# A change to a kernel

A Trainium2 kernel in Tile. Each change is traced through the code before it is run; then its result is given, and at the end why.

## The inputs

From the reference program:

~~~python
D_MODEL = 1024
BATCH = 1
SEQ = 512
DEPTH = 1
N_HEADS_A = 8
HEAD_DIM_A = 64
N_IDX_HEADS = 16
IDX_DIM = 64
TOPK_MAX = 256
N_HEADS_B = 8
QK_NOPE_DIM = 64
QK_ROPE_DIM = 32
V_DIM_B = 64
Q_LORA = 384
KV_LORA = 256
D_MIX = N_HEADS_A * HEAD_DIM_A + N_HEADS_B * V_DIM_B
D_FF = 2816
ROPE_THETA = 10000.0
EPS = 1e-6
Q_BLOCK = 128
PROJ_SIZES = (
    N_HEADS_A * HEAD_DIM_A,
    HEAD_DIM_A,
    HEAD_DIM_A,
    N_IDX_HEADS * IDX_DIM,
    IDX_DIM,
    N_IDX_HEADS,
    Q_LORA,
    KV_LORA,
    QK_ROPE_DIM,
)
D_PROJ = sum(PROJ_SIZES)
CTX_LEN = 256
GRID_W = 64
D_CONV = 1024
CONV_W = 3
N_Q_HEADS = 8
N_KV_HEADS = 2
HEAD_DIM = 128
GROUP = N_Q_HEADS // N_KV_HEADS
N_MOD = 9
Q_W = N_Q_HEADS * HEAD_DIM
KV_W = N_KV_HEADS * HEAD_DIM
PIECE_WIDTHS = (D_CONV, D_CONV, D_CONV, Q_W, KV_W, KV_W, 2 * D_MODEL)
D_IN = int(sum(PIECE_WIDTHS))
SPLITS = tuple(int(s) for s in np.cumsum(PIECE_WIDTHS)[:-1])
_drawn_inputs = setup_inputs
def setup_inputs(seed=0):
    out = dict(first_inputs(seed))
    for name, value in second_inputs(seed + 1).items():
        if name != "x":
            out[name + "_2"] = value
    return out
def setup_inputs(seed=0):
    import zlib
    import numpy as np
    out = dict(_drawn_inputs(seed))
    spreads = {}
    factors = {'g_q_lat': 5.279,
     'g_kv_lat': 3.717,
     'ctx_2': 8.0,
     'c_ctx_2': 3.475,
     'b_mod_2': 2.702,
     'norm1_g_2': 3.57,
     'norm3_g_2': 3.589,
     'q_norm_g_2': 8.0,
     'k_norm_g_2': 8.0}
    for name, (base, spread) in spreads.items():
        noise = np.random.default_rng([zlib.crc32(name.encode()), seed]).standard_normal(out[name].shape)
        drawn = base * np.exp(spread * noise) if base else spread * noise
        out[name] = __import__('jax').numpy.asarray(drawn.astype(out[name].dtype))
    for name, factor in factors.items():
        out[name] = (out[name] * factor).astype(out[name].dtype)
    return out
~~~

## The kernel

This version passes the check below. Parts that the changes do not touch are left out, as marked.

~~~python
import numpy as np
import concourse.bass as bass
import concourse.bacc as bacc
import concourse.tile as tile
from concourse import mybir
from concourse.bass_utils import run_bass_kernel_spmd
F32 = mybir.dt.float32
F32R = mybir.dt.float32r
AF = mybir.ActivationFunctionType
OP = mybir.AluOpType
AX = mybir.AxisListType
PS = bass.MemoryType.PSUM
D = 1024
S = 512
C = 256
KT = 8
FF = 22
EPS = 1e-6
NEG = -1e30
LOW = -3e38
GONE = -3.4e38
THETA = 10000.0
CH = 8
PARTS1 = [11, 11]
PARTS2 = [8, 7, 7]
VEC = {}
_n = 0
for _name, _w in (("g_ffn1", 8), ("g_mix", 8), ("g_ffn2", 8), ("g_final", 8), ("norm1", 8),
                  ("norm2", 8), ("norm3", 8), ("final", 8), ("b_mod", 72), ("conv0", 8),
                  ("conv1", 8), ("conv2", 8), ("q_lat", 3), ("kv_lat", 2), ("qA", 1), ("qB", 1),
                  ("kA", 1), ("kB", 1)):
    VEC[_name] = _n
    _n += _w
NVEC = _n
TABLES = ["ca", "sa", "ck", "sk", "cb", "sb", "cx", "sx"]
def tables():
    def ang(pos, dim_exp):
        inv = (THETA ** (-dim_exp)).astype(np.float32)
        return (pos.astype(np.float32)[None, :] * inv[:, None]).astype(np.float32)
    def cs(a):
        a = a.astype(np.float64)
        return np.cos(a).astype(np.float32), np.sin(a).astype(np.float32)
    pos = np.arange(S)
    a64 = ang(pos, np.arange(0, 64, 2) / 64.0)
    a32 = ang(pos, np.arange(0, 32, 2) / 32.0)
    inv = np.arange(32) / 32.0
    ax = np.concatenate([ang(pos // 64, inv), ang(pos % 64, inv)])
    k = np.concatenate([a64, a64, a32, np.zeros((48, S), np.float32)])
    out = []
    for a in (np.tile(a64, (4, 1)), k, np.tile(a32, (8, 1)), np.tile(ax, (2, 1))):
        out += list(cs(a))
    return np.ascontiguousarray(np.stack(out))
def blocks(w):
    k, f = w.shape
    return w.reshape(k // 128, 128, f // 128, 128).transpose(2, 0, 1, 3)
def pack(i):
    out = []
    n = [0]
    def add(b):
        b = b.reshape(-1, 128, 128)
        out.append(b)
        n[0] += len(b)
    def align(m):
        r = -n[0] % m
        if r:
            add(np.zeros((r, 128, 128), np.float32))
    def cols(w, idx):
        idx = np.asarray(idx)
        g = w[:, np.maximum(idx, 0)]
        if (idx < 0).any():
            g = np.where(idx >= 0, g, np.float32(0))
        return g
    def ffn(gate, up, down, parts, twice=False):
        g, u, d = blocks(gate), blocks(up), blocks(down)
        f0 = 0
        for n, p in enumerate(parts):
            f = f0
            if n == 0:
                for _ in range(2 if twice else 1):
                    add(np.stack([g[0], u[0], g[1], u[1]], 1))
                f = 2
            for f in range(f, f0 + p):
                add(g[f])
                add(u[f])
            for _ in range(2 if twice and n == len(parts) - 1 else 1):
                for m in range(KT):
                    add(d[m, f0:f0 + p])
            f0 += p
        align(CH)
    R = lambda a, m: list(range(a, a + m))
    ffn(i["w1_gate"][0], i["w1_up"][0], i["w1_down"][0], PARTS1)
    w = i["w_in"][0]
    qa, ka, va, qi, ki, wi, cq, ckv, kr = [int(v) for v in np.cumsum([0, 512, 64, 64, 1024, 64, 16, 384, 256])]
    for e in range(2):
        add(blocks(cols(w, R(ki + 32 * e, 32) + R(ka + 32 * e, 32) + R(kr + 16 * e, 16)
                        + ([-1] * 16 if e else R(wi, 16)) + R(va + 32 * e, 32))))
    def pairs(base, m):
        for p in range(m):
            for e in range(2):
                add(blocks(cols(w, sum([R(base + 64 * (4 * p + h) + 32 * e, 32) for h in range(4)], []))))
    pairs(qi, 4)
    add(blocks(w[:, cq:cq + 384]))
    add(blocks(w[:, ckv:ckv + 256]))
    wi_ = i["w_in"][0]
    def qaproj(p, e):
        add(blocks(cols(wi_, sum([R(qa + 64 * (4 * p + h) + 32 * e, 32) for h in range(4)], []))))
    qaproj(0, 0)
    w = i["w_uq"][0]
    for e in range(2):
        add(blocks(cols(w, sum([R(96 * h + 64 + 16 * e, 16) for h in range(8)], []))))
    qaproj(0, 1)
    wkv = i["w_ukv"][0]
    d = blocks(i["w_out"][0])
    def mla(p):
        add(blocks(cols(w, R(96 * 2 * p, 64) + R(96 * (2 * p + 1), 64))))
        add(blocks(cols(wkv, R(128 * 2 * p, 64) + R(128 * (2 * p + 1), 64))))
        if p % 2 == 0:
            align(2)
            add(blocks(cols(wkv, sum([R(128 * (2 * p + h) + 64, 64) for h in range(4)], []))).transpose(1, 0, 2, 3))
    def wout(h, m):
        add(d[m, 4 * h:4 * h + 4])
    for t in ORDER1:
        {"mla": mla, "wout": wout, "qa": qaproj}[t[1]](*t[2:])
    align(CH)
    ffn(i["w2_gate"][0], i["w2_up"][0], i["w2_down"][0], PARTS1)
    w = i["ffn1_w_in_2"][0]
    ffn(w[:, :2816], w[:, 2816:], i["ffn1_w_out_2"][0], PARTS2, True)
    w = i["w_in_2"][0]
    q0, k0, v0, g0 = 3072, 4096, 4352, 4608
    def half(base, e):
        return sum([R(base + 128 * h + 64 * a + 32 * e, 32) for h in range(2) for a in range(2)], [])
    for _ in range(2):
        for e in range(2):
            add(blocks(cols(w, half(k0, e))))
        add(blocks(w[:, v0:v0 + 256]).transpose(1, 0, 2, 3))
    wb = blocks(w)
    for what, m, e in ORDER2:
        if what == "conv":
            add(wb[(8, 16, 0)[e] + m])
        else:
            add(blocks(cols(w, half(q0 + 256 * m, e))))
    bc, ba = blocks(i["w_branch_conv_2"][0]), blocks(i["w_branch_attn_2"][0])
    gt = g0 // 128
    for m in range(KT):
        add(wb[gt + m])
        add(bc[m])
        add(wb[gt + 8 + m])
        add(ba[m])
    add(blocks(i["w_out_2"][0]))
    w = i["ffn2_w_in_2"][0]
    ffn(w[:, :2816], w[:, 2816:], i["ffn2_w_out_2"][0], PARTS1)
    align(CH)
    a = np.concatenate(out)
    return np.ascontiguousarray(a.reshape(-1, CH, 128, 128).transpose(0, 2, 1, 3)).reshape(-1, 128, CH * 128)
ORDER1 = [(-1, "mla", 0), (-1, "qa", 1, 0), (-1, "qa", 1, 1), (0, "mla", 1), (1, "mla", 2), (2, "mla", 3)]
ORDER1 += [(10 + _m, "wout", 1, _m) for _m in range(8)] + [(99, "wout", 0, _m) for _m in range(8)]
ORDER2 = [("q", _p, _e) for _p in range(4) for _e in range(2)] + [("conv", _m, _e) for _m in range(8) for _e in range(3)]
def host(i):
    f = lambda a: np.asarray(a)
    i = {k: f(v) for k, v in i.items()}
    col = lambda a: a.reshape(-1, 128).T
    vec = np.zeros((128, NVEC), np.float32)
    def put(name, a):
        a = np.asarray(a)
        vec[:, VEC[name]:VEC[name] + a.shape[1]] = a
    for name, key in (("g_ffn1", "g_ffn1"), ("g_mix", "g_mix"), ("g_ffn2", "g_ffn2"), ("norm1", "norm1_g_2"),
                      ("norm2", "norm2_g_2"), ("norm3", "norm3_g_2"), ("b_mod", "b_mod_2"),
                      ("q_lat", "g_q_lat"), ("kv_lat", "g_kv_lat")):
        put(name, col(i[key][0]))
    put("g_final", col(i["g_final"]))
    put("final", col(i["final_g_2"]))
    for j in range(3):
        put(f"conv{j}", col(i["conv_w_2"][0, j]))
    for n in "qk":
        g = i[f"{n}_norm_g_2"][0].reshape(2, 2, 32)
        for e, c in ((0, "A"), (1, "B")):
            put(n + c, np.tile(g[:, e].reshape(64), 2)[:, None])
    return {
        "xT": np.ascontiguousarray(i["x"][0].T).reshape(KT, 128, S),
        "ctxT": np.ascontiguousarray(i["ctx_2"][0].T.reshape(4, 2, 128, C).transpose(0, 2, 1, 3)).reshape(4, 128, 2 * C),
        "W": pack(i),
        "wmod": np.ascontiguousarray(i["w_mod_2"][0].T.reshape(72, 128, 2, 512).transpose(0, 2, 1, 3)),
        "cc": np.ascontiguousarray(np.broadcast_to(
            np.stack([i["c_2"][0], i["c_ctx_2"]]).reshape(2, 2, 1, 512), (2, 2, 128, 512))),
        "vec": vec,
        "tab": tables(),
    }
def build(nc, tc, a, o, stop=None):
    from contextlib import ExitStack
    with ExitStack() as es:
        pool = lambda name, bufs, **kw: es.enter_context(tc.tile_pool(name=name, bufs=bufs, **kw))
        P = dict(c=pool("consts", 1), sm=pool("small", 6), w=pool("weights", 3), a=pool("attn", 24),
                 s=pool("slots", 58), p=pool("psum", 8, space=PS),
                 d=pool("dram", 8, space=bass.MemoryType.DRAM))
        with tc.manual_schedule(engines={mybir.EngineType.PE, mybir.EngineType.SP}):
            body(nc, tc, a, o, P, stop)
def body(nc, tc, a, o, P, stop):
    V, A, G, T, Y = nc.vector, nc.scalar, nc.gpsimd, nc.tensor, nc.sync
    cp = P["c"]
    def f32(t):
        return t.bitcast(F32)
    def slot(name, dt=F32):
        return P["s"].tile([128, 512], dt, name=name, tag="s")
    def aslot(name, dt=F32):
        return P["a"].tile([128, 512], dt, name=name, tag="a")
    def psum(name):
        return P["p"].tile([128, 512], F32, name=name, tag="p")
    def small(name, w=1):
        return P["sm"].tile([128, w], F32, name=name)
    st = {"n": 0, "lo": V}
    nch = a["W"].shape[0]
    def dma(dst, src):
        Y.dma_start(dst, src)
    raw, conv_ = {}, {}
    def parts(c):
        n = 2 if c == 0 else 1
        return [slice(i * CH * 128 // n, (i + 1) * CH * 128 // n) for i in range(n)]
    def wload(c):
        if c < nch:
            raw[c] = P["w"].tile([128, CH * 128], F32, name="wraw")
            for r in parts(c):
                dma(raw[c][:, r], a["W"][c][:, r])
    def wsplit(c):
        if c < nch:
            w = raw.pop(c)
            hi = P["w"].tile([128, CH * 128], F32R, name="whi")
            lo = P["w"].tile([128, CH * 128], F32R, name="wlo")
            for r in parts(c):
                A.activation(hi[:, r], w[:, r], AF.Copy)
                st["lo"].tensor_tensor(lo[:, r], w[:, r], f32(hi[:, r]), op=OP.subtract)
            conv_[c] = hi, lo
    def take(n):
        got = []
        for _ in range(n):
            b = st["n"]
            st["n"] += 1
            if b % CH == 0:
                c = b // CH
                conv_.pop(c - 1, None)
                wload(c + 3)
                for i in {0: (0, 1), 1: (2, 3)}.get(c, (c + 2,)):
                    wsplit(i)
            j = b % CH
            got.append(tuple(t[:, 128 * j:128 * j + 128] for t in conv_[b // CH]))
        return got
    def take_wide(n):
        b = st["n"]
        assert b % n == 0 and CH % n == 0
        take(n)
        j = b % CH
        return tuple(t[:, 128 * j:128 * (j + n)] for t in conv_[b // CH])
    def align(n):
        st["n"] += -st["n"] % n
    def mm1(p, w, act, first, last):
        (wh, wl), (h, l) = w, act
        T.matmul(p, wh, h, start=first, stop=False)
        T.matmul(p, wh, l, start=False, stop=False)
        T.matmul(p, wl, h, start=False, stop=last)
    def mm(p, ws, acts):
        n = len(acts)
        for k in range(n):
            mm1(p, ws[k], acts[k], k == 0, k == n - 1)
    def split(src, alloc=slot, lo=None, n=512, name="sp"):
        h = alloc(name + "h", F32R)
        l = alloc(name + "l", F32R)
        A.activation(h[:, :n], src, AF.Copy)
        (lo or V).tensor_tensor(l[:, :n], src, f32(h[:, :n]), op=OP.subtract)
        return h, l
    vec = cp.tile([128, NVEC], F32, name="vec")
    vc = lambda name, k=0: vec[:, VEC[name] + k:VEC[name] + k + 1]
    vcs = lambda name, w=8: vec[:, VEC[name]:VEC[name] + w]
    ones = cp.tile([128, 1], F32, name="ones")
    V.memset(ones, 1.0)
    A.activation(cp.tile([128, 1], F32, name="silu_table"), ones, AF.Silu)
    x = [slot("x")]
    dma(x[0], a["xT"][0])
    dma(vec, a["vec"])
    wload(0)
    def x_load(k):
        if k < KT:
            x.append(slot("x"))
            dma(x[k], a["xT"][k])
    x_load(1)
    wload(1)
    ident = cp.tile([128, 128], F32, name="ident")
    V.memset(ident, 1.0)
    G.affine_select(out=ident, in_=ident, pattern=[[1, 128]], compare_op=OP.is_equal, fill=0.0, base=0,
                    channel_multiplier=-1)
    identr = cp.tile([128, 128], F32R, name="identr")
    V.tensor_copy(identr, ident)
    half2 = cp.tile([128, 2], F32, name="half2")
    V.memset(half2, 0.0)
    for e in range(2):
        V.memset(half2[64 * e:64 * e + 64, e:e + 1], 1.0)
    mhalf = cp.tile([128, 8], F32, name="mhalf")
    G.memset(mhalf, -0.5)
    cmf = cp.tile([128, 128], F32, name="cmf")
    G.memset(cmf, 0.0)
    G.affine_select(out=cmf, in_=cmf, pattern=[[-1, 128]], compare_op=OP.is_ge, fill=NEG, base=0,
                    channel_multiplier=1)
    cmask = cp.tile([128, 128], F32R, name="cmask")
    V.tensor_copy(cmask, cmf)
    def colsum(sq, n, rhs=None):
        rhs = ones if rhs is None else rhs
        w = rhs.shape[-1]
        p = psum("ss")
        for j in range(n // 128):
            T.matmul(p[:, w * j:w * j + w], sq[:, 128 * j:128 * j + 128], rhs, start=True, stop=True)
        return p[:, :w * n // 128]
    def rstd(src, inv, post=None, base=None):
        w = src.shape[-1]
        v = small("var", 8)[:, :w]
        if base is None:
            V.tensor_scalar(v, src, inv, EPS, op0=OP.mult, op1=OP.add)
        else:
            V.scalar_tensor_tensor(v, src, inv, base, op0=OP.mult, op1=OP.add)
        y = small("rstd", 8)[:, :w]
        G.tensor_tensor(y, v, mhalf[:, :w], op=OP.pow)
        if post is not None:
            V.tensor_scalar(y, y, post, None, op0=OP.mult)
        return y
    def bcast(y, n, per=1, name="rb", alloc=slot, first=None):
        p = psum("bc")
        if per > 1:
            w = y.shape[-1]
            wide = alloc("wide")
            V.tensor_copy(wide[:, :n].rearrange("p (c d) -> p c d", c=w), y.unsqueeze(2).to_broadcast([128, w, n // w]))
        for j in range(n // 128):
            l = wide[:, 128 * j:128 * j + 128] if per > 1 else y[:, j:j + 1].to_broadcast([128, 128])
            T.matmul(p[:, 128 * j:128 * j + 128], l, ident, start=True, stop=True)
        if first is not None:
            V.tensor_tensor(first, first, p[:, :n], op=OP.mult)
        rb = alloc(name)
        A.activation(rb[:, :n], p[:, :n], AF.Copy)
        return rb
    pending, fresh = [], []
    def tick():
        for g in list(pending):
            if next(g, "end") == "end":
                pending.remove(g)
        pending.extend(fresh)
        fresh.clear()
    def later(g):
        next(g)
        fresh.append(g)
    def drain(until=lambda: not pending and not fresh):
        while not until():
            tick()
    class Squares:
        def __init__(self):
            self.acc = None
        def add(self, t, scale=None, eng=None, last=False):
            s = slot("sq")[:, :t.shape[-1]]
            if scale is None:
                A.activation(s, t, AF.Square)
            else:
                A.activation(s, t, AF.Square, scale=scale)
            if last:
                self.last = s
            elif self.acc is None:
                self.acc = s
            else:
                (eng or G).tensor_tensor(self.acc, self.acc, s, op=OP.add)
        def early(self, inv=1.0, eps=0.0):
            self.base = small("base", 4)
            V.tensor_scalar(self.base, colsum(self.acc, 512), inv, eps, op0=OP.mult, op1=OP.add)
    def gsplit1(t, gain):
        h = slot("xh", F32R)
        l = slot("xl", F32R)
        A.activation(h, t, AF.Identity, scale=gain)
        V.scalar_tensor_tensor(l, t, gain, f32(h), op0=OP.mult, op1=OP.subtract)
        return h, l
    def silu_mul(pg, pu, rb, n=512):
        s = slot("silu")[:, :n]
        if rb is not None:
            g = slot("gate")[:, :n]
            V.tensor_tensor(g, pg, rb, op=OP.mult)
            A.activation(s, g, AF.Silu)
            V.tensor_tensor(g, pu, rb, op=OP.mult)
            G.tensor_tensor(s, s, g, op=OP.mult)
        else:
            A.activation(s, pg, AF.Silu)
            V.tensor_tensor(s, pu, s, op=OP.mult)
        return s
    wm = {"n": 0}
    macc = {e: cp.tile([128, 2, w], F32, name=f"macc{e}") for e, w in ((0, 72), (1, 40))}
    def mod_side(n):
        cc = {}
        def f():
# ... lines 390 to 395 left out
            for _ in range(n):
# ... lines 397 to 401 left out
                dma(t, a["wmod"][c, h])
                for e in range(2 if c < 40 else 1):
                    j = slot("junk")
                    V.scalar_tensor_tensor(j, t, 1.0, cc[e, h], op0=OP.mult, op1=OP.mult,
                                           accum_out=macc[e][:, h, c:c + 1])
        return f
    def mod_end():
        out = []
        for e, w in ((0, 72), (1, 40)):
            m = cp.tile([128, w], F32, name=f"mod{e}")
            V.tensor_tensor(m, macc[e][:, 0, :], macc[e][:, 1, :], op=OP.add)
            V.tensor_tensor(m, m, vcs("b_mod", w), op=OP.add)
            out.append(m)
        return out
    def ffn(acts, rb, parts, down, side=None, post=None):
        for n, p in enumerate(parts):
            hs = []
            def emit(pg, pu):
                hs.append(split(silu_mul(pg, pu, rb), alloc=aslot if len(hs) < 11 else slot, lo=G, name="ff"))
                if side:
                    side()
            f0 = 0
            if n == 0:
                ps = [psum("pk") for _ in range(4)]
                for k in range(KT):
                    act = acts(k) if callable(acts) else acts[k]
                    ws = take(4)
                    for q in range(4):
# ... lines 430 to 437 left out
            for f in range(f0, p):
                pg, pu = psum("pg"), psum("pu")
                mm(pg, take(8), acts)
                if n == 0 and f == f0:
                    if rb is not None:
                        rb = rb.bc()
                    emit(*ps[:2])
                mm(pu, take(8), acts)
                if n == 0 and f == f0:
                    emit(*ps[2:])
                emit(pg, pu)
            for m in range(KT):
                pd = psum("pd")
                mm(pd, take(p), hs)
                down(m, pd)
                if post and n == len(parts) - 1:
                    post(m)
                if side:
# ... lines 456 to 458 left out
        def __init__(self, f):
            self.f, self.got = f, []
        def __call__(self, k):
            return self.f(k)
    class Rms:
        def __init__(self, sq, n=512, inv=1.0 / D, post=None, alloc=slot):
            self.sq, self.n, self.inv, self.post, self.alloc = sq, n, inv, post, alloc
        def ss(self):
            self.y = rstd(colsum(self.sq.acc, self.n), self.inv, self.post)
        def bc(self):
            return bcast(self.y, self.n, alloc=self.alloc)[:, :self.n]
    def finish(ts):
        for k in range(KT):
            dma(o[k], ts[k])
    def down_half(m, pd):
        V.scalar_tensor_tensor(x[m], pd, 0.5, x[m], op0=OP.mult, op1=OP.add)
    class Next:
        def __init__(self, gain, keep=None):
            self.gain, self.acts, self.sq, self.keep = gain, [], Squares(), keep
        def __call__(self, m):
            self.acts.append(gsplit1(x[m], vc(self.gain, m)))
            self.sq.add(x[m], eng=V if m == KT - 1 else G)
            self.rms = Rms(self.sq)
            if self.keep is not None:
                dma(self.keep[m], x[m])
    def start_k(k):
        r = gsplit1(x[k], vc("g_ffn1", k))
        x_load(k + 2)
        if k == 0:
            wload(2)
        sq0.add(x[k])
        return r
    sq0 = Squares()
    dx1 = P["d"].tile([KT, 128, 512], F32, name="dx1", tag="dx")
# ... lines 493 to 499 left out
    def table(name):
        if name not in tab:
            t = slot("t" + name)
            dma(t, a["tab"][TABLES.index(name)])
            tab[name] = t
        return tab[name]
    def project(tiles, acts, name="pj"):
        tick()
        p = psum(name)
        mm(p, take(tiles), acts)
        return p
    def rope(pA, pB, c, s, eng=None):
        eng = eng or G
        t = [aslot("rp") for _ in range(4)]
        V.tensor_tensor(t[0], pA, c, op=OP.mult)
        V.tensor_tensor(t[1], pB, s, op=OP.mult)
        eng.tensor_tensor(t[0], t[0], t[1], op=OP.subtract)
        V.tensor_tensor(t[2], pA, s, op=OP.mult)
        V.tensor_tensor(t[3], pB, c, op=OP.mult)
        eng.tensor_tensor(t[2], t[2], t[3], op=OP.add)
        return t[0], t[2]
    def rsplit(ab, n=512, lo=G):
        return [split(t, alloc=aslot, n=n, lo=lo, name="rs") for t in ab]
    def spill(ab, n=512):
        d = P["d"].tile([4, 128, n], F32, name="spill", tag=f"d{n}")
        for r in range(2):
            for e in range(2):
                dma(d[2 * e + r], f32(ab[r][e][:, :n]))
        return d
# ... lines 529 to 537 left out
    def kstack(r0):
        h = slot("ksh", F32R)
        l = slot("ksl", F32R)
        for r in range(2):
            dma(f32(h[64 * r:64 * r + 64]), dk[0][0:2, r0:r0 + 32, :])
        dma(f32(l[:64]), dk[0][2:4, r0:r0 + 32, :])
        return h, l
    ki, ka = [], []
    krs = slot("krs", F32R)
    def k_side():
        r = rsplit(rope(*pk, ckr, skr, V), lo=V)
        yield
        dk.append(spill(r))
        yield
        ki.extend(kstack(0))
        ka.extend(kstack(32))
        for r, c in enumerate((0, 2, 0)):
            dma(f32(krs[32 * r:32 * r + 32]), dk[0][c:c + 2, 64:80, :])
    vah = slot("vah", F32R).rearrange("p (j e d) -> p j e d", j=4, e=2)
    val = slot("val", F32R).rearrange("p (j e d) -> p j e d", j=4, e=2)
    wi = cp.tile([128, 4, 16], F32, name="wi")
# ... lines 559 to 575 left out
    def stacks(d, hs):
        out = []
        for h in hs:
            t = slot("qs", F32R)
            dma(f32(t), d[:, 32 * h:32 * h + 32, :])
            out.append(t)
        return out
    def stack_logits(p, q, k, j, last=True):
        n = 128 * (j + 1)
        T.matmul(p[:, :n], q[:, 128 * j:128 * j + 128], k[0][:, :n], start=True, stop=False)
        T.matmul(p[:, :n], q[:64, 128 * j:128 * j + 128], k[1][:64, :n], start=False, stop=last)
# ... lines 587 to 595 left out
    def index(pr, hs):
        drain(lambda: pr in qst)
        for h in hs:
            for j in range(1, 4):
                n = 128 * (j + 1)
                p = psum("pi")
                stack_logits(p, qst[pr][h], ki, j)
                r = aslot("relu")
                A.activation(r[:, :n], p[:, :n], AF.Relu)
                V.scalar_tensor_tensor(score[j][:, :n], r[:, :n], wi[:, j, 4 * pr + h:4 * pr + h + 1],
                                       score[j][:, :n], op0=OP.mult, op1=OP.add)
    def q_side(key, ab, store=qst, wait=1):
        r = rsplit(ab, lo=V)
        yield
        d = spill(r)
        for _ in range(wait):
            yield
        store[key] = stacks(d, range(4))
# ... lines 614 to 618 left out
    for pr in range(1, 4):
        p = [project(8, acts)]
        if pr > 2:
            index(*heads.pop(0))
        p.append(project(8, acts))
        later(q_side(pr, rope(*p, car, sar, V)))
        if pr > 1:
            index(*heads.pop(0))
    def latent_raw(n, idx):
        raw, sq = [], Squares()
        for i in range(n):
            p = project(8, acts)
            t = slot("lat")
            V.tensor_tensor(t, p, rb, op=OP.mult)
            sq.add(t)
            raw.append(t)
            for _ in range(idx.pop(0) if idx else 0):
                index(*heads.pop(0))
        return raw, sq
    class Latent:
        def __init__(self, raw, sq, gain, inv, post=None):
            self.raw, self.gain = raw, gain
            self.rms = Rms(sq, 512, inv, post)
        def acts(self):
            r = self.rms.bc()
            out = []
            for m, t in enumerate(self.raw):
                V.scalar_tensor_tensor(t, t, vc(self.gain, m), r, op0=OP.mult, op1=OP.mult)
                out.append(split(t, lo=G, name="lt"))
            return out
    def topk():
        for r in range(16):
            for j in range(1, 4):
                n = 128 * (j + 1)
                m8 = P["sm"].tile([128, 8], F32, name="m8")
                V.max(m8, score[j][:, :n])
                V.match_replace(out=score[j][:, :n], in_to_replace=m8, in_values=score[j][:, :n],
                                imm_value=GONE)
                yield
    lq = Latent(*latent_raw(3, [1, 2, 2]), "q_lat", 1.0 / 384, 96.0 ** -0.5)
    raw0, sq0 = latent_raw(1, [])
    lq.rms.ss()
    lkv = project(8, acts)
    raw0.append(slot("lat"))
    V.tensor_tensor(raw0[1], lkv, rb, op=OP.mult)
    sq0.add(raw0[1])
    lkv = Latent(raw0, sq0, "kv_lat", 1.0 / 256)
    for t in (car, sar):
        V.tensor_scalar(t, t, 0.125, None, op0=OP.mult)
    qas, qap = {}, []
    def qa_proj(pr, e):
        qap.append(project(8, acts))
        if e:
            later(q_side(pr, rope(*qap, car, sar), qas, 5))
            qap.clear()
    qn = lq.acts()
    tcb, tsb = table("cb"), table("sb")
    qa_proj(0, 0)
    lkv.rms.ss()
    p = project(3, qn), project(3, qn)
    dpe = []
    def pe_side():
        r = rsplit(rope(*p, tcb, tsb, V), lo=V)
        yield
        dpe.append(spill(r))
        yield
    later(pe_side())
    kvn = lkv.acts()
    qa_proj(0, 1)
    PC = (slice(0, 128), slice(0, 256), slice(128, 512), slice(0, 512))
    PT = (0, 1, 0, 2)
    def soft(qk, mask):
        pt = [psum("pS") for _ in range(3)]
        Pt = [aslot("P") for _ in range(3)]
        ps = [pt[PT[j]][:, PC[j]] for j in range(4)]
        Ps = [Pt[PT[j]][:, PC[j]] for j in range(4)]
        ssum = small("ssum", 4)
        nm = small("nm", 4)
        for js in ((0, 2), (1,), (3,)):
            for j in js:
                qk(ps[j], j)
                mask(ps[j], j)
            for j in js:
                V.tensor_reduce(nm[:, j:j + 1], ps[j], axis=AX.X, op=OP.max, negate=True)
                A.activation(Ps[j], ps[j], AF.Exp, bias=nm[:, j:j + 1], accum_out=ssum[:, j:j + 1])
        def norm():
            ri = small("ri", 4)
            V.reciprocal(ri, ssum)
            for j in range(4):
                G.tensor_scalar(Ps[j], Ps[j], ri[:, j:j + 1], 1.0, op0=OP.mult, op1=OP.mult)
        return Ps, norm
    def trans(Ps):
        out = {}
        for kbs in ((0,), (1, 3), (2,)):
            pt = psum("pT")
            w = 0
            where = {}
            for kb in kbs:
                where[kb] = slice(w, w + 512 - 128 * kb)
                for j in range(kb, 4):
                    T.transpose(pt[:, w:w + 128], Ps[j][:, 128 * kb:128 * kb + 128], ident)
                    w += 128
            th = aslot("Th", F32R)
            tl = aslot("Tl", F32R)
            A.activation(th[:, :w], pt[:, :w], AF.Copy)
            V.tensor_tensor(tl[:, :w], pt[:, :w], f32(th[:, :w]), op=OP.subtract)
            for kb in kbs:
                out[kb] = th[:, where[kb]], tl[:, where[kb]]
        return out
    def pv(tr, vpad):
        po = psum("pO")
        for kb in (0, 1, 3, 2):
            vh, vl = vpad(kb)
            q0 = 128 * kb
            h, l = tr[kb]
            T.matmul(po[:, q0:], vh, h, start=kb == 0, stop=False, skip_group_check=True)
            T.matmul(po[:, q0:], vl, h, start=False, stop=False, skip_group_check=True)
            T.matmul(po[:, q0:], vh, l, start=False, stop=kb == 2, skip_group_check=True)
        return po
    def dmask(p, j):
        T.matmul(p, identr, masks[j][:, :128 * (j + 1)] if j else cmask, start=False, stop=True)
    def mmask(p, j):
        T.matmul(p[:, 128 * j:128 * j + 128], identr, cmask, start=False, stop=True)
    outs, mouts = [], []
    def out_half(lst, e, po):
        if e == 0:
            lst.append((slot("oh", F32R), slot("ol", F32R)))
        h, l = lst[-1]
        r = slice(64 * e, 64 * e + 64)
        A.activation(h[r], po[r], AF.Copy)
        V.tensor_tensor(l[r], po[r], f32(h[r]), op=OP.subtract)
    def dsa(h):
        drain(lambda: h // 4 in qas)
        q = qas[h // 4][h % 4]
        Ps, norm = soft(lambda p, j: stack_logits(p, q, ka, j, last=False), dmask)
        def rest(tr):
            out_half(outs, h % 2, pv(tr, lambda kb: tuple(t[:, kb].rearrange("p e d -> p (e d)")
                                                          for t in (vah, val))))
        return norm, lambda: trans(Ps), rest
    mp = {}
    def mla_proj(pr):
        pq = project(3, qn)
        pk = project(2, kvn)
        qnope = split(pq, name="qn")
        knope = split(pk, name="kn")
        if pr % 2 == 0:
            align(2)
            ws = [take_wide(2), take_wide(2)]
            vs = []
            for b in range(2):
                pw = psum("pv")
                for i in range(2):
                    t0, c = 256 * b + 128 * i, slice(256 * i, 256 * i + 256)
                    for k in range(2):
                        h, l = (t[:, t0:t0 + 128] for t in kvn[k])
                        wh, wl = ws[k]
                        T.matmul(pw[:, c], h, wh, start=k == 0, stop=False)
                        T.matmul(pw[:, c], l, wh, start=False, stop=False)
                        T.matmul(pw[:, c], h, wl, start=False, stop=k == 1)
                vs.append(split(pw, name="v"))
            mp["v"] = vs
        v = [[t[:, 256 * (kb % 2) + 128 * (pr % 2):256 * (kb % 2) + 128 * (pr % 2) + 128]
              for t in mp["v"][kb // 2]] for kb in range(4)]
        mp[pr] = qnope, knope, v
        if dpe:
            qpe_load(pr)
    qpes = {}
    def qpe_load(pr):
        if pr in qpes:
            return
        qpes[pr] = []
        for e in range(2):
            t = slot("qpe", F32R)
            hh = 16 * (2 * pr + e)
            for r, c in enumerate((0, 0, 2)):
                dma(f32(t[32 * r:32 * r + 32]), dpe[0][c:c + 2, hh:hh + 16, :])
            qpes[pr].append(t)
    def mla(hd):
        (qh, ql), (kh, kl), v = mp[hd // 2]
        drain(lambda: dpe)
        qpe_load(hd // 2)
        qpe = qpes[hd // 2]
        e = hd % 2
        r = slice(64 * e, 64 * e + 64)
        def qk(p, j):
            n = 128 * (j + 1)
            c = slice(128 * j, 128 * j + 128)
            T.matmul(p, qh[r, c], kh[r, :n], start=True, stop=False)
            T.matmul(p, ql[r, c], kh[r, :n], start=False, stop=False)
            T.matmul(p, qh[r, c], kl[r, :n], start=False, stop=False)
            T.matmul(p, qpe[e][:96, c], krs[:96, :n], start=False, stop=False)
        Ps, norm = soft(qk, mmask)
        def rest(tr):
            out_half(mouts, e, pv(tr, lambda kb: v[kb]))
        return norm, lambda: trans(Ps), rest
    nx = Next("g_ffn2")
    def wout(h, m):
        if h == 1:
            x[m] = slot("x")
            dma(x[m], dx1[m])
        pd = psum("pd")
        mm(pd, take(4), (outs, mouts)[h])
        V.tensor_tensor(x[m], pd, x[m], op=OP.add)
        if h == 0:
            nx(m)
    order = list(ORDER1)
    def fill(i):
        while order and order[0][0] <= i:
            t = order.pop(0)
            {"mla": mla_proj, "wout": wout, "qa": qa_proj}[t[1]](*t[2:])
    fill(-1)
    trs, rests, prev = {}, {}, None
    for i in range(18):
        if i == 8:
            for _ in topk():
                pass
            masks = {}
            for j in range(1, 4):
                n = 128 * (j + 1)
                masks[j] = slot("mask", F32R)
                V.tensor_scalar(masks[j][:, :n], score[j][:, :n], -3.3e38, NEG, op0=OP.is_gt, op1=OP.mult)
        if i < 16:
            norm, tf, rests[i] = mla(i) if i < 8 else dsa(i - 8)
            norm()
        fill(i)
        if i > 0 and prev:
            trs[i - 1] = prev()
        prev = tf if i < 16 else None
        if i > 1:
            rests.pop(i - 2)(trs.pop(i - 2))
        if i == 5:
            st["lo"] = V
    fill(99)
    align(CH)
    if stop == 2:
        return finish(x)
    st["lo"] = V
    md = {}
    def derive():
        ml, mc = mod_end()
        def gain(name, m, i, nm, base=None):
            t = cp.tile([128, 8], F32, name=nm)
            V.scalar_tensor_tensor(t, m[:, 8 * i:8 * i + 8], 1.0, vcs(name), op0=OP.add, op1=OP.mult)
            if base:
                V.tensor_tensor(t, t, vcs(base), op=OP.mult)
            return t
        def halved(m, i, nm):
            t = cp.tile([128, 8], F32, name=nm)
            V.tensor_scalar(t, m[:, 8 * i:8 * i + 8], 0.5, None, op0=OP.mult)
            return t
        md.update(ml=ml, mc=mc, g1c=gain("norm1", mc, 1, "g1c"), g1x=gain("norm1", ml, 1, "g1x", "g_final"),
                  g2c=gain("norm2", mc, 4, "g2c"), g2x=gain("norm2", ml, 4, "g2x"),
                  g3x=gain("norm3", ml, 7, "g3x"), h2x=halved(ml, 2, "h2x"), h2c=halved(mc, 2, "h2c"),
                  h8x=halved(ml, 8, "h8x"))
    col = lambda name, k: md[name][:, k:k + 1]
    mls = lambda i: (lambda k: md["ml"][:, 8 * i + k:8 * i + k + 1])
    mcs = lambda i: (lambda k: md["mc"][:, 8 * i + k:8 * i + k + 1])
    cx = []
    cxt = lambda k: cx[k // 2][:, 256 * (k % 2):256 * (k % 2) + 256]
    def shifted(t, shift, h, l):
        A.activation(h, t, AF.Identity, bias=shift)
        V.scalar_tensor_tensor(l, t, shift, f32(h), op0=OP.add, op1=OP.subtract)
    class Ctx:
        def __init__(self, gain, shift):
            self.gain, self.shift, self.sq = gain, shift, None
        def square(self, t):
            if self.sq is None:
                self.sq = Squares()
            self.sq.add(t, eng=V)
        def squares(self):
            sq = self.sq
            s = slot("sq")[:, :256]
            V.tensor_tensor(s, sq.acc[:, :256], sq.acc[:, 256:], op=OP.add)
            sq.acc = s
            self.rms = Rms(sq, 256)
        def acts(self):
            r = self.rms.bc()
            out = []
            for k in range(KT):
                if k % 2 == 0:
                    H, L, t = slot("ch", F32R), slot("cl", F32R), slot("ct")
                c = slice(256 * (k % 2), 256 * (k % 2) + 256)
                V.scalar_tensor_tensor(t[:, c], cxt(k), col(self.gain, k), r, op0=OP.mult, op1=OP.mult)
                shifted(t[:, c], self.shift(k), H[:, c], L[:, c])
                out.append((H[:, c], L[:, c]))
            return out
    class Mod:
        def __init__(self, gain, shift, final=False):
            self.gain, self.shift, self.final = gain, shift, final
            self.xg, self.sq, self.sq1 = [], Squares(), Squares()
        def __call__(self, m):
            e = V if m > KT - 3 else G
            self.sq.add(x[m], eng=e, last=m == KT - 1)
            if self.final:
                self.sq1.add(x[m], scale=vc("g_final", m), eng=e, last=m == KT - 1)
            t = slot("xg")
            A.activation(t, x[m], AF.Identity, scale=col(self.gain, m))
            self.xg.append(t)
        def ss(self):
            self.sq.early(1.0 / D, EPS)
            if self.final:
                self.sq1.early()
            y = rstd(colsum(self.sq.last, 512), 1.0 / D, base=self.sq.base)
            if self.final:
                self.y0 = y
                t = small("t4", 4)
                s1 = small("s1", 4)
                V.tensor_tensor(s1, colsum(self.sq1.last, 512), self.sq1.base, op=OP.add)
                V.tensor_tensor(t, y, y, op=OP.mult)
                V.tensor_tensor(t, t, s1, op=OP.mult)
                y1 = rstd(t, 1.0 / D)
                y = small("y01", 4)
                V.tensor_tensor(y, self.y0, y1, op=OP.mult)
            self.y = y
        def bc(self):
            self.r = bcast(self.y, 512, first=self.xg[0])
        def act(self, k, even=()):
            t = self.xg[k]
            if k:
                (V if k in even else G).tensor_tensor(t, t, self.r, op=OP.mult)
            h, l = slot("xh", F32R), slot("xl", F32R)
            shifted(t, self.shift(k), h, l)
            return h, l
    nm = Mod("g1x", mls(0), final=True)
    def post(m):
        if m == 0:
            mod_side(200)()
            derive()
            for k in range(4):
                t = slot("cx")
                dma(t, a["ctxT"][k])
                cx.append(t)
            c1 = md["c1"] = Ctx("g1c", mcs(0))
        nm(m)
        c1 = md["c1"]
        if m == 2:
            for t in cx:
                c1.square(t)
            c1.squares()
        if m == 4:
            c1.rms.ss()
        if m == 5:
            md["ca"] = c1.acts()
    ffn(nx.acts, nx.rms, PARTS1, down_half, mod_side(3), post)
    if stop == 3:
        return finish(x)
    ca = md["ca"]
    nm2 = Mod("g2x", mls(3))
    for n, p in enumerate(PARTS2):
        hs, hc = [], []
        def emit_c(pg, pu):
            sc = silu_mul(pg, pu, None, 256)
            f = len(hc)
            if f % 2 == 0:
                emit_c.t = slot("fch", F32R), slot("fcl", F32R)
            H, L = (t[:, 256 * (f % 2):256 * (f % 2) + 256] for t in emit_c.t)
            A.activation(H, sc, AF.Copy)
            G.tensor_tensor(L, sc, f32(H), op=OP.subtract)
            hc.append((H, L))
        def emit_x(pg, pu):
            hs.append(split(silu_mul(pg, pu, None), alloc=aslot, lo=G, name="ff"))
        f0 = 0
        if n == 0:
            ps = [psum("pc")[:, :256] for _ in range(4)]
            for k in range(KT):
                ws = take(4)
                for q in range(4):
                    mm1(ps[q], ws[q], ca[k], k == 0, k == KT - 1)
                if k == 2:
                    nm.ss()
                if k == 5:
                    nm.bc()
                    xa = [nm.act(0)]
            pcs = ps
            ps = [psum("pk") for _ in range(4)]
            for k in range(KT):
                if k:
                    xa.append(nm.act(k))
                ws = take(4)
                for q in range(4):
                    mm1(ps[q], ws[q], xa[k], k == 0, k == KT - 1)
                if k in (1, 3):
                    emit_c(*pcs[k - 1:k + 1])
            emit_x(*ps[:2])
            emit_x(*ps[2:])
            rb0 = bcast(nm.y0, 512)
            for k in range(KT):
                V.scalar_tensor_tensor(x[k], x[k], vc("g_final", k), rb0, op0=OP.mult, op1=OP.mult)
            f0 = 2
        for f in range(f0, p):
            ws = take(16)
            pc = psum("pc")
            mm(pc[:, :256], ws[:8], ca)
            mm(pc[:, 256:], ws[8:], ca)
            emit_c(pc[:, :256], pc[:, 256:])
            pg, pu = psum("pg"), psum("pu")
            mm(pg, ws[:8], xa)
            mm(pu, ws[8:], xa)
            emit_x(pg, pu)
        last = n == len(PARTS2) - 1
        def down_c(m, ws):
            pc = psum("pc")
            mm(pc[:, :256], ws, hc)
            V.scalar_tensor_tensor(cxt(m), pc[:, :256], col("h2c", m), cxt(m), op0=OP.mult, op1=OP.add)
        if last:
            c2 = Ctx("g2c", mcs(3))
            for m in range(KT):
                down_c(m, take(p))
                if m % 2:
                    c2.square(cx[m // 2])
            c2.squares()
        for m in range(KT):
            ws = take(p)
            pd = psum("pd")
            mm(pd, ws, hs)
            V.scalar_tensor_tensor(x[m], pd, col("h2x", m), x[m], op0=OP.mult, op1=OP.add)
            if last:
# ... lines 1036 to 1038 left out
                if m == 3:
                    ca = c2.acts()
            else:
                down_c(m, ws)
    align(CH)
# ... lines 1044 to 1047 left out
    def assemble(ab, e, dst, n, c0=0):
        for i in range(2):
            for r in range(2):
                dma(f32(dst[i][64 * r:64 * r + 64, c0:c0 + n]), f32(ab[r][i][64 * e:64 * e + 64, :n]))
# ... lines 1052 to 1075 left out
    def heads_out(name, lst):
        def done(ab):
            for e in range(2):
                t = slot(name + "h", F32R), slot(name + "l", F32R)
                assemble(ab, e, t, 512)
                lst.append(t)
        return done
    kc = slot("kch", F32R), slot("kcl", F32R)
    def kc_out(ab):
        for e in range(2):
            assemble(ab, e, kc, 256, 256 * e)
    vt = {}
    def values(b, src, ws):
        p = psum("pv")
        for i in range(2):
            c = slice(256 * i, 256 * i + 256)
            j = i if b == 0 else 2 * (b - 1) + i
            for k in range(KT):
                h, l = (t[:, 128 * j:128 * j + 128] for t in src[k])
                wh, wl = ws[k]
                T.matmul(p[:, c], h, wh, start=k == 0, stop=False)
                T.matmul(p[:, c], l, wh, start=False, stop=False)
                T.matmul(p[:, c], h, wl, start=False, stop=k == KT - 1)
        vt[b] = split(p, name="vt")
# ... lines 1100 to 1106 left out
    dx = P["d"].tile([KT, 128, 512], F32, name="dx2", tag="dx")
# ... lines 1108 to 1118 left out
    def vblk(kb, kv):
        c = slice(256 * (kb % 2) + 128 * kv, 256 * (kb % 2) + 128 * kv + 128)
        return tuple(t[:, c] for t in vt[kb // 2])
    oh = []
    class Head:
        def __init__(self, q, kv):
            self.q, self.kv = q, kv
            self.P0, self.P1 = [], []
            self.sums = small("sums", 8)
        def logits(self, j2):
# ... lines 1129 to 1144 left out
            for e in range(2):
# ... lines 1146 to 1151 left out
                self.P1.append(P1t[:, cb])
        def norm(self, j2):
            c = slice(2 * j2, 2 * j2 + 2)
            ri = small("ri2", 2)
            V.tensor_tensor(ri, self.sums[:, c], self.sums[:, 4 + 2 * j2:6 + 2 * j2], op=OP.add)
            V.reciprocal(ri, ri)
            for e in range(2):
                for t in (self.P1[2 * j2 + e], self.P0[2 * j2 + e]):
                    G.tensor_scalar(t, t, ri[:, e:e + 1], 1.0, op0=OP.mult, op1=OP.mult)
        def trans(self, kb):
            pt = psum("pT")
            for j in range(4):
                src = self.P1[j][:, 128 * kb:128 * kb + 128] if kb < 2 else self.P0[j][:, 128 * (kb - 2):128 * (kb - 1)]
                T.transpose(pt[:, 128 * j:128 * j + 128], src, ident)
            return split(pt, alloc=aslot, name="T")
        def pv(self, po, tr, kb):
            vh, vl = vblk(kb, self.kv)
            th, tl = tr
            T.matmul(po, vh, th, start=kb == 0, stop=False)
            T.matmul(po, vl, th, start=False, stop=False)
            T.matmul(po, vh, tl, start=False, stop=kb == 5)
    qt, qp = [], []
    def qproj(m, e):
        qp.append(project(8, xa))
        if e:
            later(headnorm(*qp, vc("qA"), vc("qB"), 512, 128.0 ** -0.5, (cX, sX), heads_out("q", qt)))
            qp.clear()
    yc, cvp = [], []
    def conv(m, part):
# ... lines 1181 to 1191 left out
        if part == 2:
            y = cvp[0]
            V.tensor_tensor(y, cvp[2], y, op=OP.mult)
            yc.append(split(y, alloc=slot if m < 6 else aslot, lo=G, name="yc"))
            cvp.clear()
    order = list(ORDER2)
    def nxt():
        if order:
            t = order.pop(0)
            (conv if t[0] == "conv" else qproj)(*t[1:])
    for _ in range(11):
        nxt()
    prev = None
    for h in range(9):
        drain(lambda: len(qt) > min(h, 7))
        cur = Head(qt[h], h // 4) if h < 8 else None
        tr = {}
        if prev:
            po = psum("pO")
            tr[0], tr[1] = prev.trans(0), prev.trans(1)
        if cur:
            cur.logits(0)
        nxt()
        if prev:
            prev.pv(po, tr[0], 0)
            prev.pv(po, tr[1], 1)
            tr[2], tr[3] = prev.trans(2), prev.trans(3)
        if cur:
            cur.norm(0)
            cur.logits(1)
        else:
            nxt()
        if prev:
            prev.pv(po, tr[2], 2)
            prev.pv(po, tr[3], 3)
            tr[4], tr[5] = prev.trans(4), prev.trans(5)
        if cur:
            cur.norm(1)
        nxt()
        if prev:
            prev.pv(po, tr[4], 4)
            prev.pv(po, tr[5], 5)
            oh.append(split(po, name="o"))
        prev = cur
    while order:
        nxt()
# ... lines 1238 to 1259 left out
    def down8(m, pd):
        V.scalar_tensor_tensor(x[m], pd, col("h8x", m), x[m], op0=OP.mult, op1=OP.add)
    fin = {}
    def post8(m):
        if not fin:
            fin["sq"], fin["x"] = Squares(), []
        fin["sq"].add(x[m], eng=V if m > KT - 3 else G, last=m == KT - 1)
        t = slot("xf")
        A.activation(t, x[m], AF.Identity, scale=vc("final", m))
        fin["x"].append(t)
# ... lines 1270 to 1274 left out
    for k in range(KT):
        t = fin["x"][k]
        (G if k % 3 == 2 else V).tensor_tensor(t, t, r, op=OP.mult)
        dma(o[k], t)
    assert st["n"] == a["W"].shape[0] * CH, (st["n"], a["W"].shape)
def kernel(**inputs):
    nc = bacc.Bacc("TRN2", target_bir_lowering=False, num_devices=1)
    arrays = {"in_" + k: v for k, v in host(inputs).items()}
    a = {k[3:]: nc.dram_tensor(k, v.shape, mybir.dt.from_np(v.dtype), kind="ExternalInput").ap()
         for k, v in arrays.items()}
    o = nc.dram_tensor("out", (KT, 128, S), F32, kind="ExternalOutput").ap()
    with tile.TileContext(nc, schedule_with_timeline_sim=True) as tc:
        build(nc, tc, a, o)
    r = run_bass_kernel_spmd(nc, [arrays], core_ids=[0])
    y = np.asarray(r.results[0]["out"]).reshape(D, S)
    return np.ascontiguousarray(y.T)[None]
~~~

## The check

Each version is built for the chip and then run in the instruction-level simulator with its race detector on. The run must end, and the outputs must be finite and agree with the reference within bounds. A version can fail by a data race, a semaphore race, a deadlock, NaN or inf, wrong values, a read of memory that it has not written, or a refusal by the build. The simulator fills memory that was never written with NaN and refuses most reads of bytes that still belong to an earlier tile. Tile gives a tile its slot at its first write; tiles of one tag take their slots in the order in which the code first writes them, while other ready work may be reordered; a deadlock over slots is found when the kernel is built. The race detector takes semaphore waits and drains, with what follows from them, as order. Queue order serves between TensorE's matmuls and transposes, except in the row-tile case below; on another engine it does not order a compute instruction's write after an earlier compute instruction's read, whatever the distance. It also counts as data races, when nothing orders them, two engines on one PSUM bank and 32-partition quadrant, reads included; two matmuls from different row tiles of one tiling mode into one bank and quadrant; and two Pool instructions in which different Q7 cores both read or both write the same 16 partitions, the cores being counted from each operand's start partition. A wait on an engine's compute instruction covers its earlier compute instructions. Most reads of SBUF or PSUM bytes last written under another tensor's name are refused, padding included.

## Change 1, to the kernel above

~~~diff
--- before.py
+++ after.py
@@ -827,7 +827,7 @@
             t = order.pop(0)
             {"mla": mla_proj, "wout": wout, "qa": qa_proj}[t[1]](*t[2:])
     fill(-1)
-    trs, rests, prev = {}, {}, None
+    tfs, trs, rests = {}, {}, {}
     for i in range(18):
         if i == 8:
             for _ in topk():
@@ -838,14 +838,14 @@
                 masks[j] = slot("mask", F32R)
                 V.tensor_scalar(masks[j][:, :n], score[j][:, :n], -3.3e38, NEG, op0=OP.is_gt, op1=OP.mult)
         if i < 16:
-            norm, tf, rests[i] = mla(i) if i < 8 else dsa(i - 8)
+            norm, tfs[i], rests[i] = mla(i) if i < 8 else dsa(i - 8)
             norm()
         fill(i)
-        if i > 0 and prev:
-            trs[i - 1] = prev()
-        prev = tf if i < 16 else None
-        if i > 1:
-            rests.pop(i - 2)(trs.pop(i - 2))
+        for q in (i - 2,) if i < 10 else (i - 2, i - 1) if i == 10 else (i - 1,):
+            if q in tfs:
+                trs[q] = tfs.pop(q)()
+            if q - 1 in trs:
+                rests.pop(q - 1)(trs.pop(q - 1))
         if i == 5:
             st["lo"] = V
     fill(99)
~~~

### Trace

1. The diff, in order.
 - Hunk 1: `prev` goes, and the dict `tfs` joins `trs` and `rests`. No buffer is touched.
 - Hunk 2, first lines: `tfs[i]` stores the transpose closure in place of `tf`. `rests[i]` and the `norm()` call stay.
 - Hunk 2, last lines: the `prev()` and `rests.pop(i - 2)` lines become a loop over `q`. It moves the calls of `trans` (tag "p" PSUM, tag "a" tiles `Th`/`Tl`) and of `rest` (`pO` PSUM, `outs`/`mouts` tiles under tag "s"). `fill(i)` stays ahead of that loop. No shape, pool size or semaphore is edited.

2. The old schedule, by hand. At trip i, `soft` of head i runs, then `fill(i)`, then `trans` of head i-1, then `rest` of head i-2. So `rest(7)` ran at i=9, after `fill(9)`. Heads 0 to 7 are the `mla` heads and 8 to 15 are `dsa`.

3. The new schedule, by hand.
 - i=0: q=-2, not in `tfs`; -3 not in `trs`. Nothing runs. i=1: q=-1, the same.
 - i=2: q=0, so `trans(0)`; -1 is not in `trs`.
 - i=3: q=1, so `trans(1)`, then `rest(0)`.
 - i=8: q=6, so `trans(6)`, then `rest(5)`.
 - i=9: q=7, so `trans(7)`, then `rest(6)`.
 - i=10: q=8 then 9, so `trans(8)`, `rest(7)`, `trans(9)`, `rest(8)`.
 - i=11: q=10, so `trans(10)`, `rest(9)`.
 - i=16: q=15, so `trans(15)`, `rest(14)`. i=17: q=16 is not in `tfs`; 15 is in `trs`, so `rest(15)`.
 Every head gets one transpose and one rest, in ascending order, so no key is missed and no closure runs twice. For the `mla` heads each is one trip later than before.

4. Tag "a", 24 slots. Does the extra trip of life overrun it? Each head holds 3 `P` tiles and then 6 `Th`/`Tl` tiles. At `trans(i-2)` in the delayed phase the live tiles are P of i, i-1 and i-2 (9), T of i-3 (6) and T of i-2 (6), which is 21. At i=10, `trans(8)` sees P of 10, 9, 8 (9), T of 7 (6) and T of 8 (6), again 21. After `rest(7)` and `trans(9)` there are P of 10 and 9 (6), T of 8 (6) and T of 9 (6), which is 18. The four `rs` tiles of `q_side(1)` are live at i=0, when only 3 P tiles are; the two ticks of `mla_proj(1)` in `fill(0)` issue their spill. 21 is below 24, so each first write finds a slot freed by work that precedes it, and no cycle arises.

5. Tag "p", 8 banks. `soft` takes three `pS`, `trans` three `pT` one after another, `pv` one `pO`, and each is evacuated by ACT and VectorE. The order of these takes changes but no bank is held across trips: `P` tiles live in SBUF. The double trip at i=10 takes 3+1+3+1 in sequence, each released by its own copy out. No suspicion remains on PSUM.

6. The loop variable `q`. `dsa` has a local `q = qas[...]`, and `stack_logits` is called on it through a lambda. That `q` is in the scope of `dsa`, and the lambda is consumed inside `soft` at once. The new `q` in `body` cannot alter it. In `mla`, `v`, `kh` and `r` are closure locals of each call, so deferring `rest` keeps the right ones. The `v` tiles of `mp["v"]` are held through `mp` by tile reference. This closes.

7. Who consumes the outputs of `rest`? `out_half(mouts, e, ...)` appends a new pair at e=0 and writes rows 0 to 63 there; at e=1 it writes rows 64 to 127: `r = slice(64 * e, 64 * e + 64)` and `A.activation(h[r], po[r], AF.Copy)`. The pair `mouts[3]` is appended by head 6 and completed by head 7. The reader is `mm(pd, take(4), (outs, mouts)[h])` in `wout`, where h=1 selects `mouts`. `ORDER1` places these at `(10 + _m, "wout", 1, _m)`, and `fill(i)` pops every entry with `order[0][0] <= i`. The earlier entries have keys -1, 0, 1, 2 and are gone by i=2, so `wout(1, 0)` runs in `fill(10)`.

8. Does `rest(7)` come before `fill(10)`? In the old code it was in trip 9, so yes. In step 3 it is in trip 10, and inside trip 10 the line `fill(i)` stands above `for q in ...`. When `wout(1, 0)` is traced, `mouts` has four pairs: heads 0 to 5 filled pairs 0 to 2, and head 6 at i=9 made pair 3 with only rows 0 to 63 written. `mm` takes `n = len(acts)` = 4, and at k=3 the matmul moves `h` and `l` of pair 3 over all 128 partitions.

9. Can Tile's dependency tracking repair the order? It orders a read after writes already traced. The write of rows 64 to 127 by head 7 is traced after the matmul, so it becomes a write after that read and is held behind it. TensorE is also in `manual_schedule`, so its instructions keep code order, and the `pv` of head 7 comes after the `wout` matmul. Does anything else write rows 64 to 127 of that pair earlier? `slot("oh", F32R)` only names a tile; the only writers are the two lines of `out_half`, each on 64 rows. So the matmul reads 64 partitions of both `oh` and `ol` that this tile has never written. The slots of tag "s" have been used many times, so those bytes were last written under an earlier tile's name.

10. Remaining places. `wout(1, 1)` is in `fill(11)`, after `rest(7)`, so only m=0 is hit. `wout(0, m)` has key 99 and runs after the loop; `rest(15)` is done at i=17, so `outs` is complete. The masks made at i=8 are read by `dmask` of head 8 onwards and do not depend on the moved calls. `st["lo"] = V` at i=5 changes nothing.

11. Weighing. Slots, banks and closures hold. The read of rows 64 to 127 of `mouts[3]` in `wout(1, 0)` comes before their write in trace order, and that holds on every schedule. The forecast is that the simulator refuses this matmul as a read of bytes that belong to an earlier tile, before any wrong number can reach the output.

Verdict before the run: it reads memory that it has not written, or goes out of bounds (chance of passing: 2 in 100).

### Result

The version read memory that it had not written, or went out of bounds.

~~~text
RuntimeError: Attempt to read data for sbuf tensor oh_5398 (id: 1051) accessed memory that's potentially conflicting with
  - sq_3682 (line 203, 
~~~

## Trying a fix

Steps 8 and 9 found this fault: `oh_5398` is the `oh` tile of `mouts[3]`, read by `wout(1, 0)`, and `sq_3682` an earlier tag "s" tile. The message is cut after line 203. The repair must key that `wout` past trip 10.

~~~diff
--- before.py
+++ after.py
@@ -154,5 +154,5 @@
     return np.ascontiguousarray(a.reshape(-1, CH, 128, 128).transpose(0, 2, 1, 3)).reshape(-1, 128, CH * 128)
 ORDER1 = [(-1, "mla", 0), (-1, "qa", 1, 0), (-1, "qa", 1, 1), (0, "mla", 1), (1, "mla", 2), (2, "mla", 3)]
-ORDER1 += [(10 + _m, "wout", 1, _m) for _m in range(8)] + [(99, "wout", 0, _m) for _m in range(8)]
+ORDER1 += [(11 + _m, "wout", 1, _m) for _m in range(8)] + [(99, "wout", 0, _m) for _m in range(8)]
 ORDER2 = [("q", _p, _e) for _p in range(4) for _e in range(2)] + [("conv", _m, _e) for _m in range(8) for _e in range(3)]
 def host(i):
~~~

`wout(1, 0)` now comes in `fill(11)`, after `rest(7)` of trip 10, so all of `mouts[3]` is written. The key 18 of m=7 leaves it to `fill(99)`, still ahead of `wout(0, 0)`. `pack` reads the same sequence, so the weights match. `mouts` holds its eight "s" slots slightly longer, but each `x[m]` slot is taken one trip later; the 58 slots should suffice. A slot deadlock is the small remaining risk. Chance of passing: 92 in 100.

The patched version passed the check.

The run confirms that tracing `wout(1, 0)` in `fill(11)`, after `rest(7)`, removes the refused read; nothing was run on a chip. The patch cures the fault and keeps the delay of change 1 whole. Each output projection over `mouts` moves one trip later, and m=7 leaves the loop for `fill(99)`, so it is now traced after `rest(15)`. Placing `fill(i)` below the `for q` loop would also put `rest(7)` ahead of `wout(1, 0)`, untested. So the sentence before the patch that the repair must key that `wout` past trip 10 was too strong: a later key is one repair, not the only one.

## Why change 1 failed

The deciding rule comes from the check: most reads of bytes still owned by an earlier tile are refused, and this matmul's read is one of them. Tile only holds a read behind writes already traced. Before change 1, `rest(7)` ran at the end of trip 9, ahead of `fill(10)`, and that protected the read.

The result on a chip would be wrong too, though no chip run is shown: by the code the matmul would multiply stale rows by `w_out` weights and put them into `x[0]`, with head 7 written too late.

The trace in hindsight. The forecast was right for the right cause. Steps 7 and 8 decided it, and they hold. Recounted: 16 transposes and 16 rests; 21 slots of tag "a" at the peak and 18 after `trans(9)`; half of one pair unwritten; only m=0 affected.

The message settles step 9: the bytes belonged to an earlier tile, an `sq`. Step 11's "Slots, banks and closures hold" left tag "s" unsummed. The pass of the patched version supports it for the full delay, with the double trip still at i=10. Step 10's remark on `st["lo"]` holds for the comparison whatever left-out lines set earlier: the line stands at the end of trip 5 in both versions, and the moved calls take no weights. No second fault showed.

To carry over. When a software pipeline's stage is delayed by a trip, list every consumer scheduled by trip number, here the `ORDER1` keys popped by `fill(i)`, and check that the last producer, including the second half of a shared tile, still runs in an earlier trip or above it in the same one.
